# A change to a kernel

A Trainium2 kernel in raw Bass. Each change is traced through the code before it is run; then its result is given, and at the end why.

## The inputs

From the reference program:

~~~python
D_MODEL = 1024
BATCH = 1
SEQ = 512
DEPTH = 1
MEM_LEN = 256
ATTN_HEADS = 16
ATTN_KV_HEADS = 4
HEAD_DIM = 64
WINDOW = 128
BLOCK = 128
SSD_EXPAND = 2
D_INNER = SSD_EXPAND * D_MODEL
SSD_HEAD_DIM = 64
SSD_HEADS = D_INNER // SSD_HEAD_DIM
SSD_GROUPS = 8
D_STATE = 128
CONV_K = 5
CHUNK = 128
X_HEADS = 4
X_HEAD_DIM = 128
D_FF = 4 * D_MODEL
EPS = 1e-6
Q_W = ATTN_HEADS * HEAD_DIM
KV_W = ATTN_KV_HEADS * HEAD_DIM
BC_W = SSD_GROUPS * D_STATE
XBC_W = D_INNER + 2 * BC_W
DT_W = 2 * SSD_HEADS
GATE_W = 2 * D_MODEL
OFF_K = Q_W
OFF_V = OFF_K + KV_W
OFF_Z = OFF_V + KV_W
OFF_XBC = OFF_Z + D_INNER
OFF_DT = OFF_XBC + XBC_W
OFF_GATE = OFF_DT + DT_W
D_IN_PROJ = OFF_GATE + GATE_W
CHUNK_2 = 64
ROPE_THETA = 10000.0
A_HEADS = 8
A_DK = 64
A_DV = 64
CONV_K_2 = 4
B_HEADS = 8
B_KV_HEADS = 2
B_HD = 64
IDX_HEADS = 8
IDX_HD = 64
TOPK_MAX = 256
N_GROUPS = 4
EXPERTS_PER_GROUP = 4
N_EXPERTS = N_GROUPS * EXPERTS_PER_GROUP
TOPK_IN_GROUP = 2
D_EXPERT = 256
A_QK_W = A_HEADS * A_DK
def setup_inputs(seed=0):
    out = dict(first_inputs(seed))
    for name, value in second_inputs(seed + 1).items():
        if name != "x":
            out[name + "_2"] = value
    return out
def setup_inputs(seed=0):
    import zlib
    import numpy as np
    out = dict(_drawn_inputs(seed))
    spreads = {}
    factors = {'attn_sink': 7.432,
     'conv_b': 2.708,
     'd_skip': 3.666,
     'norm_cross': 5.583,
     'norm_mem': 5.48,
     'b_gate_2': 5.098,
     'a_norm_g_2': 3.445,
     'b_router_group_2': 27.217,
     'b_router_expert_2': 12.046,
     'final_norm_g_2': 8.0,
     'norm_ffn': 3.907,
     'norm2_g_2': 3.138}
    for name, (base, spread) in spreads.items():
        noise = np.random.default_rng([zlib.crc32(name.encode()), seed]).standard_normal(out[name].shape)
        drawn = base * np.exp(spread * noise) if base else spread * noise
        out[name] = jnp.asarray(drawn.astype(out[name].dtype))
    for name, factor in factors.items():
        out[name] = (out[name] * factor).astype(out[name].dtype)
    return out
~~~

## The kernel

This version passes the check below. Parts that the changes do not touch are left out, as marked.

~~~python
from contextlib import ExitStack
import numpy as np
import concourse.bass as bass
from concourse import mybir
ALU = mybir.AluOpType
ACT = mybir.ActivationFunctionType
F32 = mybir.dt.float32
I32 = mybir.dt.int32
F32R = mybir.dt.float32r
AX = mybir.AxisListType
P = 128
T = 512
NT = T // P
D = 1024
DC = D // P
BANK = 512
EPS = 1e-6
WIDE = 256
NEG = -1e30
MEM = 256
HEADS, KV_HEADS, HD = 16, 4, 64
D_INNER, SSD_HEADS, GROUPS, D_STATE, TAPS = 2048, 32, 8, 128, 5
GH = SSD_HEADS // GROUPS
GW = D_INNER // GROUPS
X_HEADS, XD = 4, 128
D_FF = 4096
OFF_K = HEADS * HD
OFF_V = OFF_K + KV_HEADS * HD
OFF_Z = OFF_V + KV_HEADS * HD
OFF_XBC = OFF_Z + D_INNER
OFF_DT = OFF_XBC + D_INNER + 2 * GROUPS * D_STATE
OFF_GATE = OFF_DT + 2 * SSD_HEADS
AH, AD, TAPS_2 = 8, 64, 4
BH, BKV = 8, 2
# ... lines 35 to 47 left out
    def __init__(self, tensor):
        self.hi, self.lo = tensor[:, 0], tensor[:, 1]
    def shaped(self, chunks, n):
        part = Pair.__new__(Pair)
        part.hi, part.lo = (t.rearrange("p a b -> p (a b)")[:, 0:chunks * n].rearrange("p (a b) -> p a b", a=chunks)
                            for t in (self.hi, self.lo))
        return part
class Core:
    def __init__(self, nc, ctx):
        self.nc, self.ctx = nc, ctx
        self.ps = ctx.enter_context(nc.psum_tensor("ps", [P, 8, BANK], F32))
        self.ring = ctx.enter_context(nc.sbuf_tensor("ring", [P, 2, 4096], F32))
# ... lines 60 to 62 left out
        self.top = 0
# ... lines 64 to 66 left out
        self.hi_made = self.semaphore("weights_hi_made")
        self.split = self.semaphore("weights_split")
        self.pair_hi = self.semaphore("activation_hi_made")
        self.pair_made = self.semaphore("activation_split")
        self.unit_ready = self.semaphore("product_ready")
        self.unit_stored = {e: self.semaphore(f"product_stored_{e}") for e in ("act", "dve")}
        self.followed = self.semaphore("product_followed")
        self.slots = self.units = self.chunks = self.follows = 0
        self.stored = {"act": 0, "dve": 0}
        self.fence = {e: self.semaphore(f"stage_done_{e}") for e in ("pe", "act", "dve", "pool")}
    def semaphore(self, name):
        return self.ctx.enter_context(self.nc.semaphore(name))
    def take_pair(self, chunks, n):
        size = 2 * chunks * n
        self.top = -(-self.top // 8) * 8
        assert self.top + size <= self.arena_size, (self.top, size)
        t = self.nc.alloc_sbuf_tensor_at(f"pair_{self.pairs}", [P, 2, chunks, n], F32R,
                                         offset=self.arena_at + 4 * self.top)
# ... lines 85 to 90 stand in the diff
        v = self.arena[:, self.top:self.top + n]
        self.top += n
        if len(shape) == 2:
            v = v.rearrange("p (a b) -> p a b", a=shape[0])
        elif len(shape) == 3:
            v = v.rearrange("p (a b c) -> p a b c", a=shape[0], b=shape[1])
        elif len(shape) == 4:
            v = v.rearrange("p (a b c d) -> p a b c d", a=shape[0], b=shape[1], c=shape[2])
        return v
    def finish(self, eng, name):
        eng.drain().then_inc(self.fence[name], 1)
    def begin(self, eng, stage):
        if stage:
            for other in self.fence.values():
                eng.wait_ge(other, stage)
def product(nc, out, lhs, rhs, start, stop):
    nc.tensor.matmul(out, lhs[1], rhs[0], start=start, stop=False)
    nc.tensor.matmul(out, lhs[0], rhs[1], start=False, stop=False)
# ... lines 109 to 127 stand in the diff
        chunks = follows = 0
        self.slot0, self.unit0, self.stored0 = core.slots, core.units, dict(core.stored)
        if start:
            core.chunks += start[2]
        self.chunk0, self.follow0, self.landed0 = core.chunks, core.follows, list(core.raw_count)
        for j in jobs:
            for i in range(j.slots):
                first = len(self.units)
                step = dict(j=j, i=i, first=first, needs=dict(count) if j.needs and i == 0 else None,
# ... lines 137 to 145 left out
        self.count, self.chunks, self.follows = count, chunks, follows
# ... lines 147 to 152 left out
        core.chunks += repeat * chunks
        core.follows += repeat * follows
# ... lines 155 to 160 stand in the diff
        with eng.Fori(0, self.repeat) as r:
# ... lines 162 to 166 left out
    def sync(self, sp):
        core = self.core
        if self.slot0:
            sp.wait_ge(core.split, self.slot0)
        if self.repeat == 1:
            for k in range(self.n):
                if k == self.RAW and self.params:
                    self.params(sp)
                self.load(sp, k, 0)
            if self.n <= self.RAW and self.params:
                self.params(sp)
        else:
            self.rounds(sp, lambda r: [self.load(sp, k, r) for k in range(self.n)])
# ... lines 180 to 192 left out
    def split_hi(self, act, k, r):
        core, n = self.core, self.width(k)
        par = k % self.RAW
        act.wait_ge(core.landed[par], self.landed0[par] + 16 * (k // self.RAW + 1) + 16 // self.RAW * self.n * r)
        act.activation(self.pair.hi[:, k % 2, 0:n], self.raw(k)[:, 0:n], ACT.Copy).then_inc(core.hi_made, 1)
    def split_lo(self, dve, k, r):
        core, n = self.core, self.width(k)
# ... lines 200 to 228 left out
    def source_lo(self, dve, k, r):
        if k < self.n and self.plan[k]["source"]:
            step = self.plan[k]
# ... lines 232 to 236 left out
    def multiply(self, pe, k, r):
        core, nc = self.core, self.core.nc
        step = self.plan[k]
        j, first = step["j"], step["first"]
        pe.wait_ge(core.split, self.slot0 + k + 1 + r * self.n)
        self.wait_needs(pe, step, r)
        w = [t[:, k % 2, 0:j.kc * j.cols].rearrange("p (k n) -> p k n", k=j.kc) for t in (self.pair.hi, self.pair.lo)]
        a = (j.act.hi, j.act.lo)
        for u in range(j.per_slot):
            m = first + u
            bank = m % self.BANKS
            if m >= self.BANKS or self.repeat > 1:
# ... lines 249 to 252 left out
                pe.wait_ge(core.unit_stored[e], self.stored0[e] + c + r * self.count[e])
                if f > 0:
                    pe.wait_ge(core.followed, self.follow0 + f + r * self.follows)
                else:
                    assert not self.units[m - self.BANKS][2] or m < self.BANKS and self.repeat == 1
# ... lines 258 to 263 stand in the diff
                    mm = product(nc, core.ps[0:width, bank, 0:j.nt], [x[:, c, u * P:u * P + width] for x in w],
                                 [x[:, c, 0:j.nt] for x in a], **flags)
# ... lines 266 to 277 stand in the diff
                    e, c, _ = self.units[m - j.per_slot]
                    eng.wait_ge(core.unit_stored[e], self.stored0[e] + c + r * self.count[e])
                j.store(eng, i, u, core.ps[:, m % self.BANKS, :], r).then_inc(core.unit_stored[name], 1)
            elif j.follow:
                eng.wait_ge(core.unit_stored["act"], self.stored0["act"] + self.units[m][1] + r * self.count["act"])
                j.follow(eng, i, u, r).then_inc(core.followed, 1)
        if k + 2 < self.n or self.repeat > 1:
            if name == "act":
                eng.wait_ge(core.unit_ready, self.unit0 + first + j.per_slot + r * len(self.units))
# ... lines 287 to 289 left out
        if k + 1 < self.n and self.plan[k + 1]["source"]:
            if name == "act":
                eng.wait_ge(core.unit_ready, self.unit0 + first + j.per_slot + r * len(self.units))
# ... lines 293 to 295 left out
    def scalar(self, act):
        self.split_hi(act, 0, 0)
        assert not (self.plan[0]["source"] and self.repeat > 1)
        self.start_hi(act)
# ... lines 300 to 305 stand in the diff
        self.start_lo(dve)
# ... lines 307 to 316 stand in the diff
def columns_of(w, kc, width, base=0, row0=0):
    view = w.rearrange("(k p) n -> p k n", p=P)
    return lambda i, r: view[:, row0:row0 + kc, base + i * width:base + (i + 1) * width]
def feature_norm(core, stage, src, gain, dst, nt=T):
    nc, ps = core.nc, core.ps
    mark = core.top
    sq = core.take(DC, nt)
    v, r, a = core.take(nt), core.take(nt), core.take(nt)
    core.top = mark
    squares, summed, var_ready, root_ready = core.norm_sems
    k = core.norms
    core.norms += 1
    def scalar(act):
        for c in range(DC):
            act.activation(sq[:, c, :], src[:, c, :], ACT.Square).then_inc(squares, 1)
        act.wait_ge(var_ready, k + 1)
        act.activation(r, v, ACT.Sqrt).then_inc(root_ready, 1)
    def tensor(pe):
        for c in range(DC):
            pe.wait_ge(squares, DC * k + c + 1)
            mm = nc.tensor.matmul(ps[:, 4, 0:nt], core.ones, sq[:, c, :], start=c == 0, stop=c == DC - 1)
        mm.then_inc(summed, 1)
    def vector(dve):
        dve.wait_ge(summed, k + 1)
        dve.tensor_scalar(v, ps[:, 4, 0:nt], 1.0 / D, EPS, ALU.mult, ALU.add).then_inc(var_ready, 1)
        dve.wait_ge(root_ready, k + 1)
        newton_rsqrt(core, dve, v, r, a)
        for c in range(DC):
# ... lines 345 to 350 stand in the diff
    dve.tensor_tensor(a, r, r, ALU.mult)
    dve.drain()
    dve.tensor_tensor(a, a, v, ALU.mult)
    dve.drain()
    dve.tensor_scalar(a, a, -0.5, 1.5, ALU.mult, ALU.add)
    dve.drain()
    dve.tensor_tensor(r, r, a, ALU.mult)
    dve.drain()
def mixer_kernel(nc, IN, out, debug):
    with ExitStack() as ctx:
        core = Core(nc, ctx)
        ps = core.ps
# ... lines 363 to 368 stand in the diff
        PROWS = 3
        rows = core.take(PROWS, P)
        cols = core.take(PROWS * P)
        col = {}
        pieces, at = [], 0
        for name, n in (("norm_mix", 8), ("norm_cross", 8), ("norm_mem", 8), ("norm_ffn", 8), ("norm_final", 8),
# ... lines 375 to 381 left out
            done = 0
            while done < n:
                m = min(n - done, P - at % P)
                pieces.append((rows[at % P:at % P + m, at // P, :], flat[done:done + m, :]))
                done, at = done + m, at + m
        assert at <= PROWS * P
        x_at = core.top
        xT = core.take(DC, T)
        hT = core.take(DC, T)
# ... lines 391 to 398 left out
        def stage_load():
# ... lines 400 to 419 left out
            def vector(dve):
                dve.memset(rows, 0.0).then_inc(s_prow, 1)
                for c in range(DC // 2):
                    dve.wait_ge(s_turned, c + 1)
                    dve.tensor_copy(xT[:, c, :], ps[:, c, :]).then_inc(s_copied, 1)
                dve.wait_ge(s_turned, DC + 1)
                dve.tensor_copy(cols, ps[:, 0, 0:PROWS * P]).then_inc(s_made, 1)
            def scalar(act):
                for c in range(DC // 2, DC):
                    act.wait_ge(s_turned, c + 1)
                    act.activation(xT[:, c, :], ps[:, c, :], ACT.Copy)
            def tensor(pe):
# ... lines 432 to 437 left out
                pe.wait_ge(s_small, 16 * len(pieces))
# ... lines 439 to 443 left out
        s_turned_to = sem("activations_turned")
        turns = [0]
        def turn(src, dst, chunks, nt=T):
            base = turns[0]
            turns[0] += chunks
            def tensor(pe):
                for c in range(chunks):
                    for t in range(nt // P):
                        mm = nc.tensor.transpose(ps[:, c, t * P:(t + 1) * P], src[:, t, c * P:(c + 1) * P], core.ident)
                    mm.then_inc(s_turned_to, 1)
            def vector(dve):
                for c in range(chunks):
# ... lines 456 to 474 stand in the diff
            return lambda eng, i, u, acc, r: eng.tensor_tensor(dst[:, i * per_slot + u, :], acc,
                                                               dst[:, i * per_slot + u, :], ALU.add)
        def gate_store(dst, bias=None):
            def store(eng, i, u, acc, r):
                m = i * 2 + u
                return eng.activation(dst[:, m, :], acc, ACT.Sigmoid, bias=0.0 if bias is None else bias[:, m:m + 1])
            return store
        def times_store(dst, gate, per_slot=2):
# ... lines 483 to 486 left out
        def add_times_store(dst, gate, scratch, per_slot=2, wait=None):
            def store(eng, i, u, acc, r):
                m = i * per_slot + u
                if wait:
                    eng.wait_ge(*wait)
                eng.tensor_tensor(scratch[:, u % 2, :], acc, gate[:, m, :], ALU.mult)
                eng.drain()
                return eng.tensor_tensor(dst[:, m, :], dst[:, m, :], scratch[:, u % 2, :], ALU.add)
            return store
        def broadcast(src, n):
# ... lines 497 to 502 stand in the diff
            kd = core.take(KV_HEADS, T)
            v = core.take(NT, KV_HEADS * HD)
            W = 3 * P
            dist = core.take(W)
            dist2 = core.take(W)
            sink = core.take(HEADS)
            above = core.top
            attn = core.take(NT, D)
# ... lines 511 to 516 stand in the diff
                for half in range(2):
                    for copy in range(2):
                        ins = eng.activation(kd[64 * copy:64 * copy + 64, 2 * u + half, :],
                                             acc[64 * half:64 * half + 64, :], ACT.Copy)
                return ins
# ... lines 522 to 536 stand in the diff
             out_stored) = mix_sems
            first_sp = first["sp"]
            def sync(sp):
                sp.dma_start(sink, broadcast(IN["attn_sink"], HEADS)).then_inc(s_sink, 16)
                first_sp(sp)
            first["sp"] = sync
            def pool(gp):
# ... lines 544 to 550 left out
                                 pattern=[[-1, W]], channel_multiplier=1)
# ... lines 552 to 643 stand in the diff
                dve.tensor_scalar(a, x, -1.0, None, ALU.mult)
# ... lines 645 to 666 left out
            def scalar(act):
                act.wait_ge(r0, base + 1)
                act.activation(u, u, ACT.Exp).then_inc(r1, 1)
            return vector, scalar
        ssdT = None
        def stages_ssd():
            mark = core.top
# ... lines 674 to 676 left out
            H = SSD_HEADS
# ... lines 678 to 681 left out
            whole = core.take(2, NT, H)
            bias, alog = core.take(2, H), core.take(2, H)
# ... lines 684 to 689 left out
            s_par, sp0, sp1, s_a, s_exp, s_a_ready, s_sums = (
# ... lines 691 to 701 stand in the diff
            def sync(sp):
                core.begin(sp, before)
# ... lines 704 to 711 stand in the diff
                for c in range(NT):
# ... lines 713 to 722 left out
                                                       in1=alog[:, d, :], op0=ALU.mult, op1=ALU.mult)
# ... lines 724 to 732 stand in the diff
                soft_a(act)
                act.wait_ge(s_sums, 1)
                flat = lambda t: t.rearrange("p d c h -> p (d c h)")
# ... lines 736 to 744 stand in the diff
                for bank, masks in ((0, (LE, GE)), (1, (core.ones, core.ones)), (2, (GT, LT))):
# ... lines 746 to 1119 left out
            def ssd_pool(gp):
                with gp.Fori(0, GROUPS) as g:
                    def steps(n):
# ... lines 1123 to 1145 left out
                    ins.then_inc(diag_done, 1)
# ... lines 1147 to 1175 stand in the diff
            memT = core.take(DC, MEM)
# ... lines 1177 to 1180 left out
            pr, pt = core.take(3, MEM), core.take(2, MEM)
            U = X_HEADS * NT
            shift, total, den = (core.take(U) for _ in range(3))
            above = core.top
            mt = core.take(MT, D)
            s_mem, normed = sem("memory_landed"), sem("cross_probs_normed")
            (scores_ready, scores_read, shift_ready, probs_ready, probs_turned, turned_copied, out_ready,
             out_stored) = mix_sems
            U0 = HEADS * NT
            before = len(stages)
# ... lines 1191 to 1284 left out
        ROUNDS = 4
# ... lines 1286 to 1359 left out
            def scalar(act):
                act.wait_ge(pads, 1)
                first_act(act)
            first["act"] = scalar
            first_dve = first["dve"]
            def vector(dve):
                dve.memset(up[:, :, 0:PAD], 0.0).then_inc(pads, 1)
                first_dve(dve)
# ... lines 1368 to 1877 left out
            def vector(dve):
                first_dve(dve)
                angle_vector(dve)
# ... lines 1881 to 2074 left out
        def stages_moe():
# ... lines 2076 to 2247 left out
            yield Project(core, weights, [j for e in range(PER) for j in expert(e)] +
                               [down(IN["w_exp_down_2"][0].rearrange("e f n -> (e f) n"), expT)],
                               repeat=ROUNDS, start=(hP, hT, DC)).programs()
        def stages_store():
            mark = core.top
# ... lines 2253 to 2256 left out
            def tensor(pe):
                for c in range(DC):
                    for t in range(NT):
                        mm = nc.tensor.transpose(ps[:, c, t * P:(t + 1) * P], hT[:, c, t * P:(t + 1) * P], core.ident)
                    mm.then_inc(f_turned, 1)
            def vector(dve):
                for c in range(0, DC, 2):
                    dve.wait_ge(f_turned, c + 1)
                    dve.tensor_copy(final[:, :, c * P:(c + 1) * P], ps[:, c, :].rearrange("p (t n) -> p t n", t=NT))
            def scalar(act):
                for c in range(1, DC, 2):
                    act.wait_ge(f_turned, c + 1)
                    act.activation(final[:, :, c * P:(c + 1) * P], ps[:, c, :].rearrange("p (t n) -> p t n", t=NT),
                                   ACT.Copy)
            yield dict(pe=tensor, dve=vector, act=scalar)
            before = len(stages)
# ... lines 2273 to 2277 left out
            yield dict(sp=sync)
# ... lines 2279 to 2299 stand in the diff
        for st in stages_ssd():
            run(st)
        core.top = mark2 = core.top - DC * T
# ... lines 2303 to 2312 left out
        core.top = mark2
        for st in stages_moe():
            run(st)
        core.top = mark2
# ... lines 2317 to 2359 left out
    arrays, IN = {}, {}
# ... lines 2361 to 2363 left out
        IN[name] = nc.dram_tensor(f"in_{name}", a.shape, mybir.dt.from_np(a.dtype), kind="ExternalInput").ap()
# ... lines 2365 to 2372 left out
~~~

## The check

Each version is built for the chip and then run in the instruction-level simulator with its race detector on. The run must end, and the outputs must be finite and agree with the reference within bounds. A version can fail by a data race, a semaphore race, a deadlock, NaN or inf, wrong values, a read of memory that it has not written, or a refusal by the build. The simulator fills memory that was never written with NaN and refuses most reads of bytes that still belong to an earlier tile.

## Change 1, to the kernel above

~~~diff
--- before.py
+++ after.py
@@ -85,6 +85,11 @@
         self.pairs += 1
         self.top += size
         return Pair(t)
+    def pair_at(self, at, chunks, n):
+        top, self.top = self.top, at
+        pair = self.take_pair(chunks, n)
+        self.top = top
+        return pair
     def take(self, *shape):
         n = int(np.prod(shape))
         assert self.top + n <= self.arena_size, (self.top, n)
@@ -109,19 +114,28 @@
     return nc.tensor.matmul(out, lhs[0], rhs[0], start=False, stop=stop)
 class Job:
     def __init__(self, kind, weights, act, kc, cols, slots, store, on="act", nt=T, needs=False, source=None,
-                 follow=None, with_last=False):
+                 follow=None, with_last=False, fresh=None):
         self.kind, self.weights, self.act, self.kc, self.cols = kind, weights, act, kc, cols
         self.slots, self.store, self.on, self.nt, self.needs = slots, store, on, nt, needs
-        self.source, self.follow, self.with_last = source, follow, with_last
+        self.source, self.follow, self.with_last, self.fresh = source, follow, with_last, fresh
         self.per_slot = -(-cols // P) if kind == "features" else nt // P
         assert kc * cols <= Project.SLOT
         assert not follow or on == "act"
+class Beside:
+    def __init__(self, steps, **engines):
+        self.steps, self.engines = steps, engines
+        self.done = dict.fromkeys(engines, 0)
+    def upto(self, name, eng, n):
+        while name in self.engines and self.done[name] < min(n, self.steps):
+            self.engines[name](eng, self.done[name])
+            self.done[name] += 1
 class Project:
     BANKS = 4
     SLOT = 2048
     RAW = 4
-    def __init__(self, core, weights, jobs, repeat=1, start=None, params=None):
+    def __init__(self, core, weights, jobs, repeat=1, start=None, params=None, lead=None, beside=None):
         self.core, self.repeat, self.pair, self.start = core, repeat, weights, start
+        self.lead, self.beside = lead or {}, beside
         self.plan, self.units = [], []
         self.params = params
         count = {"act": 0, "dve": 0}
@@ -155,6 +169,15 @@
         for e in count:
             core.stored[e] += repeat * count[e]
         assert repeat == 1 or (self.n % self.RAW == 0 and len(self.units) % self.BANKS == 0)
+        assert not beside or repeat == 1
+        self.pieces = sum(p["j"].per_slot * p["j"].kc for p in self.plan)
+    def steps_by(self, pieces):
+        return -(-self.beside.steps * pieces // self.pieces)
+    def aside(self, name, eng, pieces):
+        if self.beside:
+            self.beside.upto(name, eng, self.steps_by(pieces))
+    def pieces_before(self, k, u):
+        return sum(p["j"].per_slot * p["j"].kc for p in self.plan[:k]) + u * self.plan[k]["j"].kc
     def rounds(self, eng, body):
         if self.repeat == 1:
             return body(0)
@@ -258,6 +281,8 @@
             for c in range(j.kc):
                 if step["source"] and u == 0:
                     pe.wait_ge(core.pair_made, self.chunk0 + step["chunks"] + c + 1 + r * self.chunks)
+                if j.fresh is not None and step["i"] == 0 and u == 0:
+                    pe.wait_ge(core.pair_made, j.fresh + c + 1)
                 flags = dict(start=c == 0, stop=c == j.kc - 1)
                 if j.kind == "features":
                     width = min(P, j.cols - u * P)
@@ -266,12 +291,15 @@
                 else:
                     mm = product(nc, core.ps[:, bank, 0:j.cols], [x[:, c, u * P:(u + 1) * P] for x in a],
                                  [x[:, c, :] for x in w], **flags)
-            mm.then_inc(core.unit_ready, 1)
+                if c == j.kc - 1:
+                    mm.then_inc(core.unit_ready, 1)
+                self.aside("pe", pe, self.pieces_before(k, u) + c + 1)
     def put(self, eng, name, k, r):
         core, step = self.core, self.plan[k]
         j, i, first = step["j"], step["i"], step["first"]
         for u in range(j.per_slot):
             m = first + u
+            self.aside(name, eng, self.pieces_before(k, u + 1))
             if j.on == name:
                 eng.wait_ge(core.unit_ready, self.unit0 + m + 1 + r * len(self.units))
                 if j.with_last:
@@ -300,6 +328,8 @@
         self.source_hi(act, 0, 0)
         if self.n > 1:
             self.split_hi(act, 1, 0)
+        if "act" in self.lead:
+            self.lead["act"](act)
         self.rounds(act, lambda r: [self.put(act, "act", k, r) for k in range(self.n)])
     def vector(self, dve):
         self.split_lo(dve, 0, 0)
@@ -307,10 +337,14 @@
         self.source_lo(dve, 0, 0)
         if self.n > 1:
             self.split_lo(dve, 1, 0)
+        if "dve" in self.lead:
+            self.lead["dve"](dve)
         self.rounds(dve, lambda r: [self.put(dve, "dve", k, r) for k in range(self.n)])
     def tensor(self, pe):
         if self.start:
             pe.wait_ge(self.core.pair_made, self.chunk0)
+        if "pe" in self.lead:
+            self.lead["pe"](pe)
         self.rounds(pe, lambda r: [self.multiply(pe, k, r) for k in range(self.n)])
     def programs(self):
         return dict(sp=self.sync, pe=self.tensor, act=self.scalar, dve=self.vector)
@@ -345,6 +379,45 @@
             dve.scalar_tensor_tensor(out=dst[:, c, :], in0=src[:, c, :], scalar=gain[:, c:c + 1], in1=r,
                                      op0=ALU.mult, op1=ALU.mult)
     return dict(act=scalar, pe=tensor, dve=vector)
+def norm_pair(core, src, gain, whole, pair, may_write):
+    nc, ps, nt = core.nc, core.ps, T
+    sq = core.take(DC, nt)
+    v, r, a = core.take(nt), core.take(nt), core.take(nt)
+    squares, summed, var_ready, root_ready = core.norm_sems
+    k = core.norms
+    core.norms += 1
+    chunk0 = core.chunks
+    core.chunks += DC
+    scaled0 = core.scaled_count
+    core.scaled_count += DC
+    def scalar(act):
+        for c in range(DC):
+            act.activation(sq[:, c, :], src[:, c, :], ACT.Square).then_inc(squares, 1)
+        act.wait_ge(var_ready, k + 1)
+        act.activation(r, v, ACT.Sqrt).then_inc(root_ready, 1)
+        act.wait_ge(*may_write)
+        for c in range(DC):
+            act.wait_ge(core.scaled, scaled0 + c + 1)
+            act.activation(pair.hi[:, c, :], whole[:, c, :], ACT.Copy).then_inc(core.pair_hi, 1)
+    def tensor(pe):
+        for c in range(DC):
+            pe.wait_ge(squares, DC * k + c + 1)
+            mm = nc.tensor.matmul(ps[:, 4, 0:nt], core.ones, sq[:, c, :], start=c == 0, stop=c == DC - 1)
+        mm.then_inc(summed, 1)
+    def vector(dve):
+        dve.wait_ge(summed, k + 1)
+        dve.tensor_scalar(v, ps[:, 4, 0:nt], 1.0 / D, EPS, ALU.mult, ALU.add).then_inc(var_ready, 1)
+        dve.wait_ge(root_ready, k + 1)
+        newton_rsqrt(core, dve, v, r, a)
+        for c in range(DC + 1):
+            if c < DC:
+                dve.scalar_tensor_tensor(out=whole[:, c, :], in0=src[:, c, :], scalar=gain[:, c:c + 1], in1=r,
+                                         op0=ALU.mult, op1=ALU.mult).then_inc(core.scaled, 1)
+            if c:
+                dve.wait_ge(core.pair_hi, chunk0 + c)
+                dve.tensor_tensor(pair.lo[:, c - 1, :], whole[:, c - 1, :], pair.hi[:, c - 1, :].bitcast(F32),
+                                  ALU.subtract).then_inc(core.pair_made, 1)
+    return dict(act=scalar, pe=tensor, dve=vector), chunk0
 def newton_rsqrt(core, dve, v, r, a):
     dve.reciprocal(r, r)
     dve.drain()
@@ -363,6 +436,7 @@
         sem = core.semaphore
         core.norm_sems = [core.semaphore(n) for n in ("squares_ready", "squares_summed", "variance_ready", "root_ready")]
         core.norms = 0
+        core.scaled, core.scaled_count = core.semaphore("norm_scaled"), 0
         core.ident = core.take(P)
         core.ones = core.take(P)
         LE, GT, LT, GE = (core.take(P) for _ in range(4))
@@ -456,19 +530,21 @@
                     dve.wait_ge(s_turned_to, base + c + 1)
                     dve.tensor_copy(dst[:, c, :], ps[:, c, 0:nt])
             return dict(pe=tensor, dve=vector)
-        def project(jobs, params=None):
+        def project(jobs, params=None, lead=None, beside=None):
             mark = core.top
-            n = max(j.source.shape[1] * j.source.shape[2] for j in jobs)
-            act, weights = core.take_pair(1, n), core.take_pair(2, Project.SLOT)
+            n = max([j.source.shape[1] * j.source.shape[2] for j in jobs if j.source is not None] or [0])
+            act, weights = n and core.take_pair(1, n), core.take_pair(2, Project.SLOT)
             core.top = mark
             last = None
             for j in jobs:
+                if j.act:
+                    continue
                 same = j.source is last
                 last = j.source
                 j.act = act.shaped(j.kc, j.nt)
                 if same:
                     j.source = None
-            return Project(core, weights, jobs, params=params).programs()
+            return Project(core, weights, jobs, params=params, lead=lead, beside=beside).programs()
         def copy_store(dst, scale=1.0, per_slot=2):
             return lambda eng, i, u, acc, r: eng.activation(dst[:, i * per_slot + u, :], acc, ACT.Copy, scale=scale)
         def add_store(dst, per_slot=2):
@@ -497,6 +573,10 @@
             return bass.AP(src.tensor, src.offset, [[0, P], [1, n]])
         mix_sems = [sem(f"attention_{n}") for n in ("scores_ready", "scores_read", "shift_ready", "probs_ready",
                                                     "probs_turned", "turned_copied", "mix_ready", "mix_stored")]
+        x_parked = nc.dram_tensor("x_parked", (P, DC, T), F32, kind="Internal").ap()
+        gate_parked = nc.dram_tensor("gate_parked", (P, DC, T), F32, kind="Internal").ap()
+        s_x_parked, s_gate_parked = sem("x_stream_parked"), sem("gate_parked")
+        hP1 = core.pair_at(x_at, DC, T)
         def stage_attention():
             mark = core.top
             qT = core.take(DC, T)
@@ -511,6 +591,9 @@
             s, pr, pt = core.take(3, W), core.take(3, W), core.take(2, W)
             U = HEADS * NT
             top, shift, total, esink, den = (core.take(U) for _ in range(5))
+            gate = core.take(DC, T)
+            staged = core.take(2, T)
+            beside_at = core.top
             core.top = above
             w = IN["w_in"][0]
             def k_store(eng, i, u, acc, r):
@@ -522,15 +605,18 @@
             def dt_store(eng, i, u, acc, r):
                 n = 2 * SSD_HEADS
                 return eng.activation(dt_raw[:, u * n:(u + 1) * n], acc[:, 0:n], ACT.Copy)
-            jobs = [Job("features", columns_of(w, DC, 256), None, DC, 256, 4, copy_store(qT, HD ** -0.5),
-                             source=hT),
-                    Job("features", columns_of(w, DC, 256, OFF_K), None, DC, 256, 1, k_store, source=hT),
-                    Job("tokens", columns_of(w, DC, 256, OFF_V), None, DC, 256, 1,
-                             lambda eng, i, u, acc, r: eng.activation(v[:, u, :], acc[:, 0:256], ACT.Copy),
-                             source=hT),
-                    Job("tokens", columns_of(w, DC, WIDE, OFF_DT), None, DC, WIDE, 1, dt_store,
-                        source=hT)]
-            first = project(jobs)
+            lead, fresh = norm_pair(core, xT, col["norm_mix"], hT, hP1, (s_x_parked, 16))
+            jobs = [Job("features", columns_of(w, DC, 256), hP1, DC, 256, 4, copy_store(qT, HD ** -0.5),
+                        fresh=fresh),
+                    Job("features", columns_of(w, DC, 256, OFF_K), hP1, DC, 256, 1, k_store),
+                    Job("tokens", columns_of(w, DC, 256, OFF_V), hP1, DC, 256, 1,
+                             lambda eng, i, u, acc, r: eng.activation(v[:, u, :], acc[:, 0:256], ACT.Copy)),
+                    Job("tokens", columns_of(w, DC, WIDE, OFF_DT), hP1, DC, WIDE, 1, dt_store)]
+            before = len(stages)
+            def park_x(sp):
+                core.begin(sp, before)
+                sp.dma_start(x_parked, xT).then_inc(s_x_parked, 16)
+            first = project(jobs, params=park_x, lead=lead)
             core.top = mark
             s_sink, s_dist, sum_ready = sem("sink_landed"), sem("distances_made"), sem("sums_ready")
             (scores_ready, scores_read, shift_ready, probs_ready, probs_turned, turned_copied, out_ready,
@@ -552,92 +638,109 @@
                 gp.drain().then_inc(s_dist, 1)
             first["pool"] = pool
             units = [(h, b, max(0, b - 1), min(NT, b + 2)) for h in range(HEADS) for b in range(NT)]
-            def tensor(pe):
-                for u in range(U + 3):
-                    if u < U:
-                        h, b, k0, k1 = units[u]
-                        r = 64 * (h % 2)
-                        if u >= 3:
-                            pe.wait_ge(scores_read, u - 2)
-                        nc.tensor.matmul(ps[:, u % 3, 0:(k1 - k0) * P], qT[r:r + 64, h // 2, b * P:(b + 1) * P],
-                                         kd[r:r + 64, h // 4, k0 * P:k1 * P], start=True, stop=True)\
-                            .then_inc(scores_ready, 1)
-                    if 2 <= u <= U + 1:
-                        n = u - 2
-                        h, b, k0, k1 = units[n]
-                        pe.wait_ge(probs_ready, n + 1)
-                        if n >= 2:
-                            pe.wait_ge(turned_copied, n - 1)
-                        for k in range(k1 - k0):
-                            mm = nc.tensor.transpose(ps[:, 3 + n % 2, k * P:(k + 1) * P],
-                                                     pr[:, n % 3, k * P:(k + 1) * P], core.ident)
-                        mm.then_inc(probs_turned, 1)
+            def tensor(pe, u):
+                if u < U:
+                    h, b, k0, k1 = units[u]
+                    r = 64 * (h % 2)
+                    if u >= 2:
+                        pe.wait_ge(scores_read, u - 1)
+                    nc.tensor.matmul(ps[:, 4 + u % 2, 0:(k1 - k0) * P], qT[r:r + 64, h // 2, b * P:(b + 1) * P],
+                                     kd[r:r + 64, h // 4, k0 * P:k1 * P], start=True, stop=True)\
+                        .then_inc(scores_ready, 1)
+                if 2 <= u <= U + 1:
+                    n = u - 2
+                    h, b, k0, k1 = units[n]
+                    pe.wait_ge(probs_ready, n + 1)
+                    if n >= 1:
+                        pe.wait_ge(turned_copied, n)
+                    for k in range(k1 - k0):
+                        mm = nc.tensor.transpose(ps[:, 6, k * P:(k + 1) * P], pr[:, n % 3, k * P:(k + 1) * P],
+                                                 core.ident)
+                    mm.then_inc(probs_turned, 1)
+                if u >= 3:
+                    n = u - 3
+                    h, b, k0, k1 = units[n]
+                    pe.wait_ge(turned_copied, n + 1)
+                    if n >= 1:
+                        pe.wait_ge(out_stored, n)
+                    for k in range(k1 - k0):
+                        mm = nc.tensor.matmul(ps[:, 7, n % 2 * HD:(n % 2 + 1) * HD], pt[:, n % 2, k * P:(k + 1) * P],
+                                              v[:, k0 + k, (h // 4) * HD:(h // 4 + 1) * HD],
+                                              start=k == 0, stop=k == k1 - k0 - 1)
+                    mm.then_inc(out_ready, 1)
+            def vector(dve, u):
+                if u == 0:
+                    dve.wait_ge(s_dist, 1)
+                    dve.tensor_tensor(dist, dist, dist2, ALU.max)
+                    dve.drain()
+                    dve.wait_ge(s_sink, 16)
+                if u < U:
+                    h, b, k0, k1 = units[u]
+                    n = (k1 - k0) * P
+                    w0 = (k0 - b + 1) * P
+                    dve.wait_ge(scores_ready, u + 1)
                     if u >= 3:
-                        n = u - 3
-                        h, b, k0, k1 = units[n]
-                        pe.wait_ge(turned_copied, n + 1)
-                        if n >= 2:
-                            pe.wait_ge(out_stored, n - 1)
-                        for k in range(k1 - k0):
-                            mm = nc.tensor.matmul(ps[:, 5 + n % 2, 0:HD], pt[:, n % 2, k * P:(k + 1) * P],
-                                                  v[:, k0 + k, (h // 4) * HD:(h // 4 + 1) * HD],
-                                                  start=k == 0, stop=k == k1 - k0 - 1)
-                        mm.then_inc(out_ready, 1)
-            def vector(dve):
-                dve.wait_ge(s_dist, 1)
-                dve.tensor_tensor(dist, dist, dist2, ALU.max)
-                dve.drain()
-                dve.wait_ge(s_sink, 16)
-                for u in range(U + 3):
-                    if u < U:
-                        h, b, k0, k1 = units[u]
-                        n = (k1 - k0) * P
-                        w0 = (k0 - b + 1) * P
-                        dve.wait_ge(scores_ready, u + 1)
-                        if u >= 3:
-                            dve.wait_ge(probs_ready, u - 2)
-                        dve.scalar_tensor_tensor(out=s[:, u % 3, 0:n], in0=dist[:, w0:w0 + n],
-                                                 scalar=-(2.0 ** (-8.0 * (h + 1) / HEADS)),
-                                                 in1=ps[:, u % 3, 0:n], op0=ALU.mult, op1=ALU.add)\
-                            .then_inc(scores_read, 1)
-                        dve.drain()
-                        dve.tensor_reduce(top[:, u:u + 1], s[:, u % 3, 0:n], AX.X, ALU.max)
-                        dve.drain()
-                        dve.tensor_scalar(shift[:, u:u + 1], top[:, u:u + 1], sink[:, h:h + 1], -1.0,
-                                          ALU.max, ALU.mult).then_inc(shift_ready, 1)
+                        dve.wait_ge(probs_ready, u - 2)
+                    dve.scalar_tensor_tensor(out=s[:, u % 3, 0:n], in0=dist[:, w0:w0 + n],
+                                             scalar=-(2.0 ** (-8.0 * (h + 1) / HEADS)),
+                                             in1=ps[:, 4 + u % 2, 0:n], op0=ALU.mult, op1=ALU.add)\
+                        .then_inc(scores_read, 1)
+                    dve.drain()
+                    dve.tensor_reduce(top[:, u:u + 1], s[:, u % 3, 0:n], AX.X, ALU.max)
+                    dve.drain()
+                    dve.tensor_scalar(shift[:, u:u + 1], top[:, u:u + 1], sink[:, h:h + 1], -1.0,
+                                      ALU.max, ALU.mult).then_inc(shift_ready, 1)
+                if u >= 3:
+                    n = u - 3
+                    h, b = units[n][:2]
+                    dve.wait_ge(sum_ready, n + 1)
+                    dve.tensor_tensor(den[:, n:n + 1], total[:, n:n + 1], esink[:, n:n + 1], ALU.add)
+                    dve.drain()
+                    dve.reciprocal(den[:, n:n + 1], den[:, n:n + 1])
+                    dve.drain()
+                    dve.wait_ge(out_ready, n + 1)
+                    dve.tensor_scalar(attn[:, b, h * HD:(h + 1) * HD], ps[:, 7, n % 2 * HD:(n % 2 + 1) * HD],
+                                      den[:, n:n + 1], None, ALU.mult).then_inc(out_stored, 1)
+            def scalar(act, u):
+                if u == 0:
+                    act.wait_ge(s_sink, 16)
+                if u < U:
+                    h, b, k0, k1 = units[u]
+                    n = (k1 - k0) * P
+                    act.wait_ge(shift_ready, u + 1)
                     if u >= 3:
-                        n = u - 3
-                        h, b = units[n][:2]
-                        dve.wait_ge(sum_ready, n + 1)
-                        dve.tensor_tensor(den[:, n:n + 1], total[:, n:n + 1], esink[:, n:n + 1], ALU.add)
-                        dve.drain()
-                        dve.reciprocal(den[:, n:n + 1], den[:, n:n + 1])
-                        dve.drain()
-                        dve.wait_ge(out_ready, n + 1)
-                        dve.tensor_scalar(attn[:, b, h * HD:(h + 1) * HD], ps[:, 5 + n % 2, 0:HD],
-                                          den[:, n:n + 1], None, ALU.mult).then_inc(out_stored, 1)
-            def scalar(act):
-                act.wait_ge(s_sink, 16)
-                for u in range(U + 2):
-                    if u < U:
-                        h, b, k0, k1 = units[u]
-                        n = (k1 - k0) * P
-                        act.wait_ge(shift_ready, u + 1)
-                        if u >= 3:
-                            act.wait_ge(probs_turned, u - 2)
-                        act.activation(pr[:, u % 3, 0:n], s[:, u % 3, 0:n], ACT.Exp, bias=shift[:, u:u + 1],
-                                       accum_out=total[:, u:u + 1]).then_inc(probs_ready, 1)
-                        act.activation(esink[:, u:u + 1], sink[:, h:h + 1], ACT.Exp, bias=shift[:, u:u + 1])\
-                            .then_inc(sum_ready, 1)
-                    if u >= 2:
-                        n = u - 2
-                        h, b, k0, k1 = units[n]
-                        act.wait_ge(probs_turned, n + 1)
-                        if n >= 2:
-                            act.wait_ge(out_ready, n - 1)
-                        act.activation(pt[:, n % 2, 0:(k1 - k0) * P], ps[:, 3 + n % 2, 0:(k1 - k0) * P], ACT.Copy)\
-                            .then_inc(turned_copied, 1)
-            return first, dict(pe=tensor, dve=vector, act=scalar), attn
+                        act.wait_ge(probs_turned, u - 2)
+                    act.activation(pr[:, u % 3, 0:n], s[:, u % 3, 0:n], ACT.Exp, bias=shift[:, u:u + 1],
+                                   accum_out=total[:, u:u + 1]).then_inc(probs_ready, 1)
+                    act.activation(esink[:, u:u + 1], sink[:, h:h + 1], ACT.Exp, bias=shift[:, u:u + 1])\
+                        .then_inc(sum_ready, 1)
+                if 2 <= u <= U + 1:
+                    n = u - 2
+                    h, b, k0, k1 = units[n]
+                    act.wait_ge(probs_turned, n + 1)
+                    if n >= 2:
+                        act.wait_ge(out_ready, n - 1)
+                    act.activation(pt[:, n % 2, 0:(k1 - k0) * P], ps[:, 6, 0:(k1 - k0) * P], ACT.Copy)\
+                        .then_inc(turned_copied, 1)
+            def park_store(eng, i, u, acc, r):
+                m = 2 * i + u
+                if m >= 2:
+                    eng.wait_ge(s_gate_parked, 16 * (m - 1))
+                return eng.activation(staged[:, m % 2, :], acc, ACT.Sigmoid)
+            core.top = beside_at
+            gates = project([
+                Job("features", columns_of(w, DC, 256, OFF_GATE + D), hP1, DC, 256, 4, park_store),
+                Job("features", columns_of(w, DC, 256, OFF_GATE), hP1, DC, 256, 4, gate_store(gate))],
+                beside=Beside(U + 3, pe=tensor, dve=vector, act=scalar))
+            core.top = mark
+            gates_sp, act0 = gates["sp"], core.stored["act"] - 16
+            def store_gates(sp):
+                gates_sp(sp)
+                for m in range(8):
+                    sp.wait_ge(core.unit_stored["act"], act0 + m + 1)
+                    sp.dma_start(gate_parked[:, m, :], staged[:, m % 2, :]).then_inc(s_gate_parked, 16)
+            gates["sp"] = store_gates
+            return first, gates, attn, gate
         def softplus(x, u, a, b, ready, base, act_too):
             r0, r1 = ready
             def vector(dve):
@@ -691,11 +794,10 @@
                 sem(n) for n in ("ssd_parameters_landed", "softplus_arg", "softplus_exp", "a_log_exp", "decay_exp",
                                  "log_decays_ready", "decay_sums_ready"))
             before = len(stages)
-            parked = nc.dram_tensor("parked", (2, P, DC, T), F32, kind="Internal").ap()
-            s_parked, s_unparked, s_h_hi = sem("streams_parked"), sem("streams_back"), sem("ssd_input_hi_made")
+            parked = nc.dram_tensor("parked", (P, DC, T), F32, kind="Internal").ap()
+            s_parked, s_unparked = sem("streams_parked"), sem("streams_back")
             here = core.top
-            core.top = x_at
-            hP = core.take_pair(DC, T)
+            hP = hP1
             core.top = merged_at
             wP = core.take_pair(2, DC * P)
             core.top = here
@@ -704,8 +806,7 @@
                 sp.dma_start(bias.rearrange("p d h -> p (d h)"), broadcast(IN["dt_bias"], 2 * H)).then_inc(s_par, 16)
                 sp.dma_start(alog.rearrange("p d h -> p (d h)"), broadcast(IN["a_log"], 2 * H)).then_inc(s_par, 16)
                 sp.dma_start(dskip, broadcast(IN["d_skip"], H)).then_inc(s_par, 16)
-                sp.dma_start(parked[0], xT).then_inc(s_parked, 16)
-                sp.dma_start(parked[1], merged).then_inc(s_parked, 16)
+                sp.dma_start(parked, merged).then_inc(s_parked, 16)
             soft_v, soft_a = softplus(raw, u_, a_, b_, (sp0, sp1), 0, None)
             def decay_vector(dve):
                 dve.wait_ge(s_par, 48)
@@ -724,9 +825,6 @@
                 ins.then_inc(s_a_ready, 1)
                 dve.wait_ge(s_exp, 1)
                 dve.tensor_tensor(wst, wst, dt, ALU.mult)
-                for c in range(DC):
-                    dve.wait_ge(s_h_hi, c + 1)
-                    dve.tensor_tensor(hP.lo[:, c, :], hT[:, c, :], hP.hi[:, c, :].bitcast(F32), ALU.subtract)
             def decay_scalar(act):
                 act.wait_ge(s_par, 48)
                 act.activation(alog, alog, ACT.Exp).then_inc(s_a, 1)
@@ -736,9 +834,7 @@
                 act.activation(flat(into), ps[:, 0, 0:2 * NT * H], ACT.Exp)
                 act.activation(flat(whole), ps[:, 1, 0:2 * NT * H], ACT.Exp)
                 act.activation(flat(wst), ps[:, 2, 0:2 * NT * H], ACT.Exp).then_inc(s_exp, 1)
-                act.wait_ge(s_parked, 32)
-                for c in range(DC):
-                    act.activation(hP.hi[:, c, :], hT[:, c, :], ACT.Copy).then_inc(s_h_hi, 1)
+                act.wait_ge(s_parked, 16)
             def decay_tensor(pe):
                 pe.wait_ge(s_a_ready, 1)
                 n = NT * H
@@ -1147,29 +1243,25 @@
                     for n in range(4, 8):
                         steps(n)
             ssd = dict(sp=ssd_sync, pe=ssd_tensor, act=ssd_scalar, dve=ssd_vector, pool=ssd_pool)
-            def whole_again(dve):
-                for c in range(DC):
-                    dve.tensor_tensor(hT[:, c, :], hP.hi[:, c, :].bitcast(F32), hP.lo[:, c, :].bitcast(F32), ALU.add)
             def unpark(sp):
-                core.begin(sp, before + 3)
-                sp.dma_start(merged, parked[1]).then_inc(s_unparked, 16)
-                sp.dma_start(xT, parked[0]).then_inc(s_unparked, 16)
+                core.begin(sp, before + 2)
+                sp.dma_start(gate, gate_parked).then_inc(s_unparked, 16)
+                sp.dma_start(merged, parked).then_inc(s_unparked, 16)
+                sp.dma_start(xT, x_parked).then_inc(s_unparked, 16)
             gate = core.arena[:, inner:inner + DC * T].rearrange("p (a b) -> p a b", a=DC)
             core.top = inner + DC * T
             scratch = core.take(2, T)
             w_branch = IN["w_ssd_branch"][0]
             join = project(
-                [Job("features", columns_of(w, DC, 256, OFF_GATE + D), None, DC, 256, 4, gate_store(gate),
-                          source=hT)] +
                 [Job("features", columns_of(w_branch, DC, 256, row0=c), None, DC, 256, 4,
-                     add_times_store(merged, gate, scratch, wait=(s_unparked, 32)), on="dve",
+                     add_times_store(merged, gate, scratch, wait=(s_unparked, 48)), on="dve",
                      source=ssdT[:, c:c + DC, :])
                  for c in (0, DC)] +
                 [Job("features", columns_of(IN["w_out"][0], DC, 256), None, DC, 256, 4, add_store(xT),
                           on="dve", source=merged, needs=True)],
                 params=unpark)
             core.top = mark
-            return dict(sp=sync, pe=decay_tensor, act=decay_scalar, dve=decay_vector), ssd, dict(dve=whole_again), join
+            return dict(sp=sync, pe=decay_tensor, act=decay_scalar, dve=decay_vector), ssd, join
         def stages_cross():
             mark = core.top
             MT = MEM // P
@@ -2279,21 +2371,16 @@
         stages = []
         run = stages.append
         run(stage_load())
-        run(feature_norm(core, 1, xT, col["norm_mix"], hT))
         dt_raw = core.take(NT * 2 * SSD_HEADS)
         merged_at = core.top
         merged = core.take(DC, T)
         mark2 = core.top
-        proj_qkv, attention, attn = stage_attention()
+        proj_qkv, attention, attn, gate = stage_attention()
         run(proj_qkv)
         run(attention)
-        mark = core.top
         attnT = core.take(DC, T)
-        gate = core.take(DC, T)
         run(turn(attn, attnT, DC))
-        w1 = IN["w_in"][0]
         run(project([
-            Job("features", columns_of(w1, DC, 256, OFF_GATE), None, DC, 256, 4, gate_store(gate), source=hT),
             Job("features", columns_of(IN["w_attn_branch"][0], DC, 256), None, DC, 256, 4,
                      times_store(merged, gate), on="dve", source=attnT)]))
         core.top = mark2
~~~

### Trace

1. Hunks in order.
 - `pair_at`: a pair at a given arena offset.
 - `Job.fresh`, `Beside`, and `lead`/`beside` in `Project`.
 - `steps_by`, `aside`, `pieces_before`: spread side steps over product pieces.
 - `multiply`: waits on `pair_made` for `fresh`; increments `unit_ready` at the last chunk, then calls `aside`.
 - `put`, `scalar`, `vector`, `tensor`: call side steps or leads.
 - `norm_pair`: bank 4; semaphores `scaled`, `pair_hi`, `pair_made`.
 - `project`: accepts preset `act`.
 - `x_parked`, `gate_parked`, `hP1` at `x_at`.
 - Attention: `gate`, `staged`; banks 4 to 7; runs beside a gate projection whose SP program appends parking DMAs.
 - SSD: one stream parked, input split removed, `unpark` loads three tensors.
 - Top level: separate norm removed; `gate` comes from attention.

2. `norm_pair`. `hP1` spans 2·8·512 = 8192 floats from `x_at`; the old code also laid `hP` there over `xT` and `hT`. Can `hi[c]` destroy `xT[c]` too early? ACT waits `s_x_parked` 16 (the DMA read has landed) and `scaled0 + c + 1` (DVE has read `src[c]`). ACT's own squares precede `var_ready` through `summed`. For `lo[c-1]`, DVE waits `pair_hi >= chunk0 + c`; ACT raised that only after `scaled` reached c, so `whole[c-1]` is complete. At c = 1 and at c = 8 this holds. Closed by `dve.wait_ge(core.pair_hi, chunk0 + c)`.

3. `fresh`: slot 0, unit 0 waits `pair_made >= fresh + 1` up to `fresh + 8`. `core.chunks += DC` precedes the `Project`, so later counts follow on. `park_x` calls `core.begin(sp, before)` with `before` = 1, so `xT` is loaded before it is read. The lead's bank 4 is apart from product banks 0 to 3.

4. Attention PSUM.
 - Scores use bank `4 + u % 2`. At u = 2 PE waits `scores_read` 1, which frees bank 4; at u = 63 it waits 62, the read of unit 61.
 - Bank 6 serves every transpose. At n = 1 PE waits `turned_copied` 1.
 - Bank 7 alternates columns. PE waits `out_stored` n before unit n, so no DVE read meets a PE write.
 Different banks keep these apart from the projection.

5. Can the interleaving of `Beside` itself block? There are 67 steps over 16 units of 8 pieces, 128 pieces. ACT and DVE run `steps_by(8(m+1))` before handling unit m. For m = 0 that is ceil(67·8/128) = 5 steps; PE emits unit 0's increment and reaches 5 steps at the same piece. Inside unit m PE needs peers no further than ACT and DVE go before handling unit m. For m = 15 all three reach 67. No cycle from the side steps.

6. The gate projection's SP program. `gates_sp(sp)` runs first, then
 `sp.wait_ge(core.unit_stored["act"], act0 + m + 1)` and `sp.dma_start(gate_parked[:, m, :], staged[:, m % 2, :])`.
 `gates_sp` is `Project.sync`: with `repeat == 1` it issues `self.load(sp, k, 0)` for k = 0 to 7 (two jobs of 4 slots). No parking DMA is issued until all eight loads have been issued.

7. What does load 7 need? `RAW = 4` and `par = k % self.RAW`; `ring` is 2·4096 = 8192 floats, four slots of 2048. Load 7 reuses the buffer of slot 3. The body of `load` is left out. The prologue `sp.wait_ge(core.split, self.slot0)` shows that SP guards ring reuse with `split`, and both splits read `raw(k)`. A correct load 7 therefore follows the split of slot 3, including its high half on ACT.

8. When does ACT split slot 3? `scalar` splits slots 0 and 1 beforehand. Later splits stand in `put` behind `if k + 2 < self.n`, after the loop over `u`. Slot 2 follows units 0 and 1; slot 3 follows units 2 and 3, in `put(k=1)`.

9. ACT by hand. k = 0: m = 0 and m = 1 store to `staged` 0 and 1 with no parking wait; then slot 2 is split, which releases SP's load 6. k = 1, u = 0: `park_store` has m = 2, so `eng.wait_ge(s_gate_parked, 16 * (m - 1))` asks for 16. Only `store_gates` increments that semaphore, and its first DMA stands behind load 7. Load 7 stands behind slot 3's split, and that split stands behind this very wait on ACT. The cycle is ACT m = 2 → SP parking DMA 0 → SP load 7 → ACT split of slot 3 → ACT m = 2.

10. Could another path break it? SP is one program in order, and a semaphore wait is held by the issuing sequencer; the Trainium skill's DMA page says that DMA engines do not wait themselves. ACT is strict FIFO. `s_gate_parked` starts at 0 and nothing else raises it. The cycle is independent of timing. The DVE low half of slot 3 also needs `hi_made`, so it does not help.

11. Remaining: where does `gate` live afterwards? From `mark`: `qT` 4096, `kd` 2048, `v` 1024, distances 768, `sink` 16 gives 7952; `attn` to 12048; `s`, `pr` to 14352; `pt` to 15120; five statistics to 15440; `gate` 15440 to 19536. The top returns to `mark`. Then `attnT` takes 0 to 4096, the activation pair reaches 12288 and the weight pair 20480. The weight pair covers all of `gate`, which `times_store(merged, gate)` reads in that stage. That is a second fault: overwritten gates, and an ACT split of slot 3 not ordered with DVE's reads of the first gate chunks. It comes in a later stage than step 9.

12. SSD: `unpark` waits for fences at `before + 2`, matching one removed stage, and `add_times_store` waits 48 for three DMAs. The parked gate has no explicit SP wait on its last increments; that too is later. The arena total cannot be formed, since its size is left out.

13. Ranking: the cycle of step 9 is met first, in the attention stage, and on every schedule. The gate overlap lies two stages behind it and would not be reached. The reservation is the unseen body of `load`; without a split wait there, the ring itself would race. The forecast is a deadlock among SP, ACT and the parking semaphore.

Verdict before the run: it deadlocks (chance of passing: 3 in 100).

### Result

The version deadlocked.

~~~text
DeadlockException: Deadlock detected!
simulate(): machine quiescent with 11 timeline(s) still parked — deadlock:
  Core 0: ACT waits for SP, SP waits for DVE, DVE waits for PE, PE waits for ACT.
  The program has branches, so an instruction said to be still to come may never run.
  Core 0: ACT is stuck at I-14504 (Activation, kernel.py:729): gate_parked (Sem138) is 0 and must be >= 16. SP I-131 (DMACopy, kernel.py:741) would add 16, but comes 1 instruction after I-129, where SP is stuck; 7 more instructions would add to it.
  Core 0: SP is stuck at I-129 (DMACopy, kernel.py:212): weights_split (Sem105) is 10 and must be >= 11. DVE I-10084 (TensorTensor, kernel.py:224) would add 1, but comes 23 instructions after I-10054, where DVE is stuck; 85 more instructions would add to it.
  Core 0: DVE is stuck at I-10054 (TensorScalarPtr, kernel.py:702): attention_mix_ready (Sem135) is 11 and must be >= 12. PE I-1255 (Matmult, kernel.py:667) would add 1, but comes 4 instructions after I-1250, where PE is stuck; 100 more instructions would add to it.
  Core 0: PE is stuck at I-1250 (Matmult, kernel.py:657): attention_turned_copied (Sem134) is 11 and must b
~~~

## Trying a fix

Step 9 names this cycle: ACT wants `gate_parked` 16 at m = 2, while SP sits at load 7 with `weights_split` 10 of 11. DVE and PE trail ACT's side steps. Step 11's gate overlap, the unordered parking increments and the unawaited last parkings are mended too.

~~~diff
--- before.py
+++ after.py
@@ -194,5 +194,5 @@
         if self.repeat == 1:
             for k in range(self.n):
-                if k == self.RAW and self.params:
+                if k == (self.n - 1 if self.beside else self.RAW) and self.params:
                     self.params(sp)
                 self.load(sp, k, 0)
@@ -592,5 +592,4 @@
             U = HEADS * NT
             top, shift, total, esink, den = (core.take(U) for _ in range(5))
-            gate = core.take(DC, T)
             staged = core.take(2, T)
             beside_at = core.top
@@ -728,18 +727,23 @@
                     eng.wait_ge(s_gate_parked, 16 * (m - 1))
                 return eng.activation(staged[:, m % 2, :], acc, ACT.Sigmoid)
+            act0 = core.stored["act"]
+            def store_gates(sp):
+                for m in range(8):
+                    sp.wait_ge(core.unit_stored["act"], act0 + m + 1)
+                    if m:
+                        sp.wait_ge(s_gate_parked, 16 * m)
+                    sp.dma_start(gate_parked[:, m, :], staged[:, m % 2, :]).then_inc(s_gate_parked, 16)
             core.top = beside_at
             gates = project([
                 Job("features", columns_of(w, DC, 256, OFF_GATE + D), hP1, DC, 256, 4, park_store),
                 Job("features", columns_of(w, DC, 256, OFF_GATE), hP1, DC, 256, 4, gate_store(gate))],
-                beside=Beside(U + 3, pe=tensor, dve=vector, act=scalar))
+                params=store_gates, beside=Beside(U + 3, pe=tensor, dve=vector, act=scalar))
             core.top = mark
-            gates_sp, act0 = gates["sp"], core.stored["act"] - 16
-            def store_gates(sp):
-                gates_sp(sp)
-                for m in range(8):
-                    sp.wait_ge(core.unit_stored["act"], act0 + m + 1)
-                    sp.dma_start(gate_parked[:, m, :], staged[:, m % 2, :]).then_inc(s_gate_parked, 16)
-            gates["sp"] = store_gates
-            return first, gates, attn, gate
+            gates_act = gates["act"]
+            def gates_landed(act):
+                gates_act(act)
+                act.wait_ge(s_gate_parked, 16 * 8)
+            gates["act"] = gates_landed
+            return first, gates, attn
         def softplus(x, u, a, b, ready, base, act_too):
             r0, r1 = ready
@@ -2376,5 +2380,6 @@
         merged = core.take(DC, T)
         mark2 = core.top
-        proj_qkv, attention, attn, gate = stage_attention()
+        gate = core.take(DC, T)
+        proj_qkv, attention, attn = stage_attention()
         run(proj_qkv)
         run(attention)
~~~

Load 6 needs only slot 2's split, after units 0 and 1. Parkings then serve units 0 to 7, which need no load 7. Each parking follows the previous one's full count, and ACT's last wait puts all 128 under the stage fence. The kept gate shifts attention by 4096 floats but leaves its 28752-float peak unchanged; the branch weights end at 24576. Left-out code in the later stages could still fail. Chance of passing: 72 in 100.

The patched version passed the check.

The pass bears out the patch as a whole, not each hunk; the patched version was not run on a chip. The cycle is cured with more order than needed: load 7 needs parkings 0 and 1 ahead of it, yet follows all eight, and each parking awaits the one before. "DVE and PE trail ACT's side steps" is false: ACT had finished u = 12, while both stood at u = 14. A semaphore per `staged` slot would let two parkings overlap.

## Why change 1 failed

Program order on SP and ACT joins with their semaphore waits into a cycle; the rule comes from the code and the message. Before the change ACT's gate stores wrote SBUF directly and awaited no parking DMA. The Trainium skill's debugging page names unsatisfiable semaphore waits as a cause of hangs, and its DMA page puts a DMA's wait on the issuing sequencer, so a chip would hang too (not run).

The trace in hindsight. The forecast was right, and steps 6 to 9 decided it. Step 9's cycle is shorter than the printed one: `weights_split` is raised by DVE, which was held earlier by PE. Step 7 inferred the guard in the left-out `load`, and the message settles it.

Step 11's second fault recounts correctly (no run showed it). The patched version takes `gate` before attention's `mark` and keeps it below the branch stage's buffers. Step 12's missing wait is real in the code; the patched version has ACT wait for 128 at the end of the gate stage, and the fence carries that to `unpark`.

The trace missed that two parking DMAs in flight shared one semaphore, so a count of 16·(m − 1) could be filled in part by parking m − 1. The patched version orders each parking after the full count of those before it.

To carry over. When stores from a small staging buffer are appended to a load program, check that each DMA freeing a staging slot is issued before any load whose own wait needs the engine that fills the buffer to pass that slot's reuse.
